# A change to a kernel

A Trainium2 kernel in Tile. Each change is traced through the code before it is run; then its result is given, and at the end why.

## The inputs

From the reference program:

~~~python
D_MODEL = 1024
BATCH = 1
SEQ = 256
DEPTH = 2
ATT_HEADS = 4
ATT_DIM = 64
ATT_QK = ATT_HEADS * 2 * ATT_DIM
ATT_WIDTH = ATT_HEADS * 2 * ATT_DIM
ROT_DIM = ATT_DIM // 4
ROPE_THETA = 500000.0
Q_BLOCK = 128
GDN_HEADS = 4
GDN_DK = 128
GDN_DV = 128
GDN_WIDTH = GDN_HEADS * GDN_DV
GDN_CONV_CH = 2 * GDN_HEADS * GDN_DK + GDN_WIDTH
CONV_K = 4
GDN_CHUNK = 64
IN_COLS = 2 * ATT_QK + ATT_WIDTH + GDN_CONV_CH + GDN_WIDTH + 2 * GDN_HEADS + 2 * D_MODEL
D_FF = 2816
N_EXPERTS = 8
TOP_K = 2
D_EXPERT = 3584
MOE_BLOCK = 256
NORM_EPS = 1e-6
MAX_POS_OFFSET = 4096
kernel_name = 'hybrid_diffattn_gdn_moe_block'
~~~

The reference program's inputs, by name, type and shape:

~~~text
x: float32 [1, 256, 1024]
positions: int32 [1, 256]
norm_mix_w: float32 [2, 1024]
w_in: float32 [2, 1024, 5640]
q_norm_w: float32 [2, 64]
k_norm_w: float32 [2, 64]
lam_vec: float32 [2, 4, 64]
subln_w: float32 [2, 128]
conv_w: float32 [2, 4, 1536]
a_log: float32 [2, 4]
dt_bias: float32 [2, 4]
gdn_norm_w: float32 [2, 128]
w_branch_a: float32 [2, 512, 1024]
w_branch_b: float32 [2, 512, 1024]
w_out: float32 [2, 1024, 1024]
norm_ffn_w: float32 [2, 1024]
ffn_w_gate_up: float32 [1, 1024, 5632]
ffn_w_down: float32 [1, 2816, 1024]
router_w: float32 [1, 1024, 8]
router_b: float32 [1, 8]
moe_w_gate_up: float32 [1, 8, 1024, 7168]
moe_w_down: float32 [1, 8, 3584, 1024]
~~~

## The kernel

This version passes the check below. Parts that the changes do not touch are left out, as marked.

~~~python
import math
from contextlib import ExitStack
import numpy as np
import concourse.bass as bass
import concourse.bacc as bacc
import concourse.tile as tile
from concourse import mybir
from concourse.bass_utils import run_bass_kernel_spmd
F32 = mybir.dt.float32
F32R = mybir.dt.float32r
I32 = mybir.dt.int32
AF = mybir.ActivationFunctionType
ALU = mybir.AluOpType
AX = mybir.AxisListType
P = 128
S = 256
NB = S // P
D = 1024
KD = D // P
DEPTH = 2
NRAW = 5
# ... lines 22 to 25 left out
UNIT = 2048
# ... lines 27 to 31 left out
D_EXP = 3584
# ... lines 33 to 36 left out
K_TRI, K_IOTA, K_JLT, K_ROPE, K_TOK, K_KEPT = 0, 256, 384, 448, 456, 460
# ... lines 38 to 42 left out
def few(q):
    return RANKS[q] >= 5
def shape_constants():
# ... lines 46 to 53 left out
    c[:, K_ROPE:K_ROPE + 8] = np.float32(ROPE_THETA) ** (-np.arange(0, 16, 2, dtype=np.float32) / np.float32(16))
    c[:, K_TOK:K_TOK + 4] = np.arange(P)[:, None] + np.array([0, P, S, 0])
    c[:, K_POS:K_POS + 8] = RANKS
    c[:, K_POS + 8:K_POS + 16] = [HALF if few(i) else P for i in range(N_EXP)]
# ... lines 58 to 65 left out
class Even:
    def __init__(self, pool, small):
        self.pool, self.small = pool, small
    def tile(self, shape, dtype, past=0, **kw):
        n = math.prod(shape[1:])
        if past:
            return self.pool.tile([shape[0], n + 128], dtype, **kw)[:, past:past + n].rearrange("p (a b) -> p a b", a=shape[1])
        return (self.small if n % 64 else self.pool).tile(shape, dtype, **kw)
def build(ctx, tc, nc, A, out, upto=99):
    whp = hp = None
    PSUM = bass.MemoryType.PSUM
    cp = Even(ctx.enter_context(tc.tile_pool(name="cp", bufs=1)), ctx.enter_context(tc.tile_pool(name="cs", bufs=1)))
    rawp = ctx.enter_context(tc.tile_pool(name="rawp", bufs=NRAW))
    cb = ctx.enter_context(tc.tile_pool(name="cb", bufs=1))
    V, T, G, SC = nc.vector, nc.tensor, nc.gpsimd, nc.scalar
    x = cp.tile([P, NB, D], F32, name="x")
    ident = cp.tile([P, P], F32, name="ident")
    nc.sync.dma_start(x[:, 0, :], A["x"][0, 0:P, :])
    nc.sync.dma_start(ident, A["ident"])
    nc.sync.dma_start(x[:, 1, :], A["x"][0, P:S, :])
    K = cp.tile([P, K_KEPT], F32, name="K")
    tri = K[:, K_TRI:K_TRI + 256]
    ones = K[:, K_TRI + 128:K_TRI + 256]
# ... lines 89 to 123 left out
    def split(raw_ap, shape, name):
        h = whp.tile(shape, F32R, tag="wh", name=f"wh_{name}")
        lo = whp.tile(shape, F32R, tag="wl", name=f"wl_{name}")
        n = shape[1] // pieces[0]
        for i in range(pieces[0]):
            q = slice(i * n, (i + 1) * n)
            SC.copy(h[:, q], raw_ap[:, q])
            V.tensor_tensor(lo[:, q], raw_ap[:, q], h[:, q], op=ALU.subtract)
        return h, lo
    def block(tag, name, shape=(P, UNIT), dtype=F32):
        return cb.tile(list(shape), dtype, tag=tag, name=name)
    ring, nraw, halves = [None] * NRAW, [0], [2]
    def load(src):
        tag = ring[nraw[0] % len(ring)]
        nraw[0] += 1
        name = f"raw{nraw[0]}"
        if tag is None:
            raw = rawp.tile([P, UNIT], F32, tag="raw", name=name)
        else:
            raw = block(tag, name)
        n = UNIT // halves[0]
# ... lines 145 to 148 left out
    class Parts:
        PLACES = dict(cv=[("c0", 0), ("c0", 512)], cs=[("c0", 1024), ("c0", 1536)], qt0=[("c1", 0)], qt1=[("c1", 1024)],
                      av=[("c2", 0)], Ti=[("c2", 1024)], pr_=[("c3", 0), ("c3", 768)], hna0=[("c3", 1536)], hna1=[("c4", 1152)],
                      M=[("c4", 0)], ra=[("c4", 1664)], rb=[("c4", 1792)], rc_=[("c4", 1920)], E0=[("c5", 0)],
                      vn=[("c5", 1024)], Si=[("c6", 0)], E1=[("c6", 1024)], N1=[("c6", 1536)],
                      X0=[("c7", 0)], X1=[("c7", 512)], Nb0=[("c7", 1024)], Nb1=[("c7", 1536)])
        def __init__(self, pool, l):
            self.pool, self.turns = pool, {}
            self.blocks = {f"c{i}": block(f"c{i}", f"blk{l}{i}") for i in range(8)}
        def tile(self, shape, dtype, name, tag=None, **kw):
            tag = tag or name
            if tag not in self.PLACES:
                return self.pool.tile(shape, dtype, name=name, tag=tag, **kw)
            i = self.turns.get(tag, 0)
            self.turns[tag] = i + 1
            where, o = self.PLACES[tag][i % len(self.PLACES[tag])]
            v = self.blocks[where][0:shape[0], o:o + math.prod(shape[1:])]
            dims = "abcd"[:len(shape) - 1]
            return v.rearrange(f"p ({' '.join(dims)}) -> p {' '.join(dims)}", **dict(zip(dims, shape[1:])))
    def weight_cols(w, u0, nk, name):
        subs = []
        for u in range(nk // 4):
            raw = load(w[u0 + u]).rearrange("p (k n) -> p k n", k=4)
            for s in range(2):
                h, lo = split(raw[:, 2 * s:2 * s + 2, :], [P, 2, 512], f"{name}_{u}_{s}")
                subs.append((4 * u + 2 * s, h, lo))
        return subs
    def weight_rows(w, u, name):
        raw = load(w[u]).rearrange("p (k n) -> p k n", k=2)
        return [split(raw[:, s, :], [P, D], f"{name}_{s}") for s in range(2)]
    class Stream:
# ... lines 180 to 183 left out
        def load_to(self, n):
            while len(self.raws) < min(n, len(self.units)):
                c, u = self.units[len(self.raws)]
                self.raws.append(load(c["w"][c["u0"] + u]).rearrange("p (k n) -> p k n", k=4))
        def split_to(self, n):
            while len(self.subs) < min(n, 2 * len(self.units)):
                i = len(self.subs)
                self.load_to(i // 2 + 1 + NRAW)
                c, u = self.units[i // 2]
                raw = self.raws[i // 2][:, 2 * (i % 2):2 * (i % 2) + 2, :]
                self.subs.append(split(raw, [P, 2, 512], f"{c['name']}_{u}_{i % 2}"))
        def run(self, done, now):
            i = 0
            for c in self.chunks:
# ... lines 198 to 201 left out
                if c["held"]:
                    self.split_to(i + nk // 2)
                    for b in range(NB):
                        o = ps[b].rearrange("p a s -> p (a s)")
                        bs = slice(b * P, (b + 1) * P)
                        for k in range(nk):
                            wh, wl = (w[:, k % 2, :] for w in self.subs[i + k // 2])
                            mm(o, ah[:, k, bs], wh, k == 0, False)
                            mm(o, ah[:, k, bs], wl, False, False)
                            mm(o, al[:, k, bs], wh, False, k == nk - 1)
                            yield 0.645
                    i += nk // 2
                for s in range(0 if c["held"] else nk // 2):
                    self.split_to(i + 3)
                    wh, wl = self.subs[i]
                    i += 1
                    for t in range(4):
                        if tok:
# ... lines 220 to 223 left out
                            mm(o, ah[:, k, bs], wh[:, t // 2, :], first, False)
                            mm(o, ah[:, k, bs], wl[:, t // 2, :], False, False)
                            mm(o, al[:, k, bs], wh[:, t // 2, :], False, last)
                        else:
                            o = ps[t // 2][:, t % 2, :]
                            q = slice(t * P, (t + 1) * P)
                            for kk in range(2):
                                k = 2 * s + kk
                                first, last = k == 0, k == nk - 1
                                mm(o, wh[:, kk, q], ah[:, k, :], first and t % 2 == 0, False)
                                mm(o, wh[:, kk, q], al[:, k, :], False, False)
# ... lines 235 to 238 left out
    def interleave(chains, stream):
        done, now = {}, [0.0]
        live = [[g(done, now), 0.0, None] for g in chains]
        fill = stream.run(done, now)
        while live or fill is not None:
            for st in live:
                if st[2] is not None and st[2] in done:
                    st[1], st[2] = done[st[2]], None
                if st[2] is None and st[1] <= now[0]:
                    try:
                        r = next(st[0])
# ... lines 250 to 258 left out
            else:
                if fill is not None:
                    try:
                        r = next(fill)
# ... lines 263 to 268 left out
    def mm(o, lhsT, rhs, start, stop):
        T.matmul(o, lhsT, rhs, start=start, stop=stop)
    def wstat(subs, act, nt, ps, nk):
        ah, al = act
        for k0, wh, wl in subs:
            for t in range(nt):
                o = ps[t // 2][:, t % 2, :]
                cs_ = slice(t * P, (t + 1) * P)
                for kk in range(2):
                    k = k0 + kk
                    first, last = k == 0, k == nk - 1
                    mm(o, wh[:, kk, cs_], ah[:, k, :], first and t % 2 == 0, False)
                    mm(o, wh[:, kk, cs_], al[:, k, :], False, False)
# ... lines 282 to 305 left out
    def turn_x(kp):
        ps = psb([P, 2, S], "pnt")
        for b in range(NB):
            for i in range(2):
                k = 2 * kp + i
                T.transpose(ps[:, i, b * P:(b + 1) * P], x[:, b, k * P:(k + 1) * P], ident)
        return ps
    def turned(pool, w, name, past=0):
        if past:
            both = pool.tile([P, 2 * KD, S], F32R, past=past, tag="hh", name=f"hh_{name}")
            hh, hl = both[:, 0:KD, :], both[:, KD:2 * KD, :]
# ... lines 317 to 328 left out
    def scales(pool):
# ... lines 330 to 333 left out
        for b in range(NB):
            mm(pr[:, b * P:(b + 1) * P], rc[:, b:b + 1].to_broadcast([P, P]), ident, True, True)
# ... lines 336 to 346 left out
    def attention_constants(mp):
# ... lines 348 to 366 left out
        TWO_PI = 2.0 * math.pi
        c1 = 6.28125
        c2 = float(np.float32(np.round((TWO_PI - c1) * 2.0 ** 21) / 2.0 ** 21))
        c3 = float(np.float32(TWO_PI - c1 - c2))
        MAGIC = 12582912.0
        for i, (off, add) in enumerate(((0.25, math.pi / 2), (0.0, 0.0))):
            n = cp.tile([P, NB, 8], F32, name=f"n{i}")
            V.tensor_scalar(n, ang, 1.0 / TWO_PI, off, op0=ALU.mult, op1=ALU.add)
# ... lines 375 to 377 left out
            V.scalar_tensor_tensor(r, n, -c1, ang, op0=ALU.mult, op1=ALU.add)
            V.scalar_tensor_tensor(r, n, -c2, r, op0=ALU.mult, op1=ALU.add)
            V.scalar_tensor_tensor(r, n, -c3, r, op0=ALU.mult, op1=ALU.add)
# ... lines 381 to 384 left out
    def mixer(l, mp):
# ... lines 386 to 425 left out
        def square_sums(src, name):
# ... lines 427 to 429 left out
            for b in range(NB):
                for h in range(HEADS):
                    mm(ps[:, b, h:h + 1], sq[:, h, b * P:(b + 1) * P], ones[:, 0:1], True, True)
            return ps
        def head_norm(b, po, bank, extra, name):
# ... lines 435 to 444 left out
            on = mp.tile([P, HEADS, P], F32, name="on", **tmp)
            V.tensor_tensor(on, po, r[:, :, None].to_broadcast([P, HEADS, P]), op=ALU.mult)
            def turn():
                pt_ = bank([P, HEADS, P], "pont")
                for h in range(HEADS):
                    T.transpose(pt_[:, h, :], on[:, h, :], ident)
                return pt_
            return turn
        def gdn_pre(done, now):
# ... lines 454 to 464 left out
            for b in range(NB):
                T.transpose(pb2[:, b, :], bT[:, b * P:(b + 1) * P], ident[0:16, 0:16])
# ... lines 467 to 495 left out
            mm(pgc[:, 1, :], ones, gg[:, 0, :], True, False)
# ... lines 497 to 499 left out
            for hh in range(2):
                pr = psb([P, 2, S], "pr")
                for i in range(2):
                    h = 2 * hh + i
                    for b in range(NB):
                        mm(pr[:, i, b * P:(b + 1) * P], gc[:, b, h:h + 1].to_broadcast([P, P]), ident, True, True)
# ... lines 506 to 529 left out
        idb = ident[:, None, :].to_broadcast([P, HEADS, P])
# ... lines 531 to 600 left out
        def gdn_post(done, now):
            yield "cv"
            for b in range(NB):
                pv = psb([P, HEADS, P], "pv")
                for h in range(HEADS):
                    T.transpose(pv[:, h, :], vT[:, h, b * P:(b + 1) * P], ident)
# ... lines 607 to 644 left out
            for b, turn in enumerate((turn0, turn1)):
                pt_ = turn()
# ... lines 647 to 674 left out
        def attention(done, now):
            yield "ak"
            for b in range(NB):
# ... lines 678 to 691 left out
                for m in range(2):
                    ptq = psc([P, HEADS, P], "ptq")
                    for h in range(HEADS):
                        T.transpose(ptq[:, h, :], qt[b][:, m, 2 * h:2 * h + 2, :].rearrange("p a d -> p (a d)"), ident)
# ... lines 696 to 725 left out
            def turn(h, pr_):
                pat = psc([P, NB, S], "pat")
                for b in range(NB):
                    for kb in range(b + 1):
                        T.transpose(pat[:, kb, b * P:(b + 1) * P], pr_[:, 0, (b + kb) * P:(b + kb + 1) * P], ident)
                V.tensor_copy(aT[h // 2][:, h % 2, 0, :], pat[:, 0, :])
                V.tensor_copy(aT[h // 2][:, h % 2, 1, P:S], pat[:, 1, P:S])
            pr = scores(0)
            for h in range(HEADS):
# ... lines 735 to 740 left out
                turn(h, pr)
# ... lines 742 to 745 left out
            turns = []
            for b in range(NB):
# ... lines 748 to 752 left out
                turns.append(head_norm(b, po[b], psc, None, "a"))
# ... lines 754 to 756 left out
            for b in range(NB):
                pt_ = turns[b]()
# ... lines 759 to 809 left out
        def chunk(name, w, u0, nk, a, tok, evict, lat, need=None, held=False):
            return dict(name=name, w=w, u0=u0, nk=nk, act=a, tok=tok, evict=evict, lat=lat, need=need, held=held)
# ... lines 812 to 818 left out
        stream = Stream([
# ... lines 820 to 835 left out
            chunk("wo1", wo, 2, KD, Late(mg, "h", "l"), True, out_evict(1), 0.0, held=True),
# ... lines 837 to 846 left out
    def ffn(l, fp):
# ... lines 848 to 858 left out
        def down(c, ah, al):
            w2 = weight_rows(wd, c, f"fd{c}")
            steps = [(s, n, b) for s in range(2) for n in range(2) for b in range(NB)]
            if 2 * c + 1 == nff - 1:
                steps.sort(key=lambda t: t[1:])
            for s, n, b in steps:
                wh, wl = w2[s]
                first, last = c + s == 0, 2 * c + s == nff - 1
                bs, ns = slice(b * P, (b + 1) * P), slice(512 * n, 512 * (n + 1))
                mm(po[b][n], ah[:, s, bs], wh[:, ns], first, False)
                mm(po[b][n], ah[:, s, bs], wl[:, ns], False, False)
                mm(po[b][n], al[:, s, bs], wh[:, ns], False, last)
        pend = None
        for c in range(nff // 2):
            pg, pu = [bank(f"pf{i}") for i in range(2)]
            wstat(weight_cols(wg, 2 * c, KD, f"fg{c}"), act, 4, [pg, pu], KD)
            gt = fp.tile([P, 2, S], F32, tag="gt", bufs=2, name="gt")
            up = fp.tile([P, 2, S], F32, tag="up", bufs=2, name="up")
            V.tensor_tensor(gt, pg, rB, op=ALU.mult)
            SC.activation(gt, gt, AF.Silu)
            V.tensor_tensor(up, pu, rB, op=ALU.mult)
            V.tensor_tensor(gt, gt, up, op=ALU.mult)
            ah = fp.tile([P, 2, S], F32R, tag="ah", bufs=3, name="ah")
            al = fp.tile([P, 2, S], F32R, tag="al", bufs=3, name="al")
            SC.copy(ah, gt)
            V.tensor_tensor(al, gt, ah, op=ALU.subtract)
            if pend:
                down(*pend)
            pend = (c, ah, al)
        down(*pend)
        with tc.high_priority():
            for n in range(2):
                for b in range(NB):
                    xs = x[:, b, 512 * n:512 * (n + 1)]
                    V.tensor_tensor(xs, xs, po[b][n], op=ALU.add)
    def moe(l, ep, wp, dram, over):
        NS, E = P, N_EXP
        nch = D_EXP // 512
        def pin(ins):
            return tc.keep_in_program_order(ins)
        class Weights:
            def __init__(self, srcs, name, ahead=False):
                self.srcs, self.name, self.ahead = srcs, name, ahead
                self.raws, self.his, self.los = [], [], []
            def hi(self, n):
                while len(self.his) < min(n, len(self.srcs)):
                    i = len(self.his)
                    raw = load(source(*self.srcs[i]))
                    if self.ahead and i == 0:
# ... lines 908 to 914 stand in the diff
            def lo(self, n):
                while len(self.los) < min(n, len(self.srcs)):
# ... lines 917 to 924 stand in the diff
                    if i or not self.ahead:
# ... lines 926 to 933 stand in the diff
        def source(name, q, u):
            if number[q] is None:
                number[q] = nc.values_load(who[0:1, q:q + 1], engines=[mybir.EngineType.SP], min_val=0, max_val=E - 1)
            return A[name][number[q], u]
        def sources(order):
            srcs, prev = [], []
            for q, c in order:
                srcs += [("moe_w_gate_up", q, u + i) for u in (2 * c, 14 + 2 * c) for i in range(2)] + prev
                prev = [("moe_w_down", q, 2 * c + i) for i in range(2)]
            return srcs + prev
        def both(many, little, start, end):
            at = {start + round(i * (end - start) / (len(little) - 1)): v for i, v in enumerate(little)}
# ... lines 946 to 952 stand in the diff
            todo, taken = {}, set()
# ... lines 954 to 970 stand in the diff
        W.lo(1)
        with tc.high_priority():
            wn = ep.tile([P, D], F32, tag="hTe", bufs=2, name="wn")
            nc.scalar.dma_start(wn, A["norm_moe"].partition_broadcast(P))
            V.tensor_scalar(wn, wn, math.sqrt(D), None, op0=ALU.mult)
            rw = ep.tile([P, KD, E], F32, name="rw")
            nc.scalar.dma_start(rw, A["router_w"].rearrange("p (k n) -> p k n", k=KD))
            wc = cols[:, V_FFN + 8 * l:V_FFN + 8 * l + 8]
            V.scalar_tensor_tensor(rw, rw, math.sqrt(D), wc[:, :, None].to_broadcast([P, KD, E]), op0=ALU.mult, op1=ALU.mult)
            kp = ep.tile([P, 3 * E], F32, name="kp")
            nc.scalar.dma_start(kp, A["consts"][:, K_POS:K_COLS])
            hT = ep.tile([P, KD, S], F32, tag="hTe", bufs=2, name="hTr")
            xs = [ep.tile([P, D], F32, tag=("xs0", "hTf")[b], name=f"xs{b}") for b in range(NB)]
            pl = [psc([P, E], f"pl{b}", b) for b in range(NB)]
            ss = ep.tile([P, NB, 2], F32, name="nss")
            a = ep.tile([P, NB], F32, name="nra")
            r = ep.tile([P, NB], F32, name="nr")
            work = ep.tile([P, 512], F32, tag="eup", name="work")
            gt, eq = (work[:, i * NB * E * E:(i + 1) * NB * E * E].rearrange("p (b e j) -> p b e j", b=NB, e=E) for i in range(2))
            rank, lg, ex = (work[:, 2 * NB * E * E + i * NB * E:2 * NB * E * E + (i + 1) * NB * E].rearrange("p (b e) -> p b e", b=NB)
                            for i in range(3))
            sel = ep.tile([P, NB, E], F32, name="sel")
            slot0 = ep.tile([P, NB, 1], F32, name="slot0")
            iota0 = work[:, 384:512]
            iota = K[:, K_IOTA:K_IOTA + P]
            G.tensor_copy(iota0, iota)
            jlt = K[:, K_JLT:K_JLT + 64].rearrange("p (e j) -> p e j", e=E)
            slot = ep.tile([P, NB, E], F32, name="slot")
            def scores(b, n):
                ns = slice(512 * n, 512 * (n + 1))
                ps = psb([P, 4, P], "pnt")
                for i in range(4):
                    T.transpose(ps[:, i, :], x[:, b, (4 * n + i) * P:(4 * n + i + 1) * P], ident)
# ... lines 1004 to 1008 left out
            def choose(b):
# ... lines 1010 to 1018 left out
                V.tensor_reduce(rank[:, b, :], gt[:, b], axis=AX.X, op=ALU.add)
                V.tensor_scalar(sel[:, b, :], rank[:, b, :], 1.5, None, op0=ALU.is_lt)
                pc = psa([P, E], "pc")
                for i in range(b):
                    mm(pc, ones, sel[:, i, :], i == 0, False)
                mm(pc, tri[:, 0:P], sel[:, b, :], b == 0, True)
                V.tensor_tensor(slot0[:, b, :], sel[:, b, 0:1], pc[:, 0:1], op=ALU.mult)
                V.tensor_tensor(slot[:, b, :], sel[:, b, :], pc, op=ALU.mult)
                for n in range(2):
                    ns = slice(512 * n, 512 * (n + 1))
                    SC.activation(xs[b][:, ns], xs[b][:, ns], AF.Copy, scale=r[:, c])
            def weigh(b, n):
                ns = slice(512 * n, 512 * (n + 1))
                (G, V)[n].tensor_tensor(xs[b][:, ns], x[:, b, ns], wn[:, ns], op=ALU.mult)
            for b in range(NB):
                scores(b, 0)
                weigh(b, 0)
            for b in range(NB):
                scores(b, 1)
                weigh(b, 1)
                choose(b)
        gate = ep.tile([P, NB, E], F32, name="gate")
        slotp = ep.tile([P, NB, E], F32, name="slotp")
        iota2 = ep.tile([P, P], F32, name="iota2")
        halves2 = ep.tile([P, HALF], F32, name="halves2")
        for i in range(2):
            G.tensor_copy(iota2[:, HALF * i:HALF * (i + 1)], iota[:, 0:HALF])
        G.tensor_tensor(halves2, ident[:, 0:HALF], ident[:, HALF:P], op=ALU.add)
        held = ep.tile([P, NB, E, 3], F32, name="held")
        xd = dram.tile([S, D], F32, name="xd")
        acc = dram.tile([S + P, D], F32, name="acc")
        for b in range(NB):
            nc.scalar.dma_start(xd[b * P:(b + 1) * P, :], xs[b])
        cint = ep.tile([P, 1], I32, name="cint")
# ... lines 1053 to 1059 stand in the diff
            pin(V.tensor_scalar(cnt[:, 1, 0:1], cnt[:, 0, 0:1], float(S + 1), None, op0=ALU.add))
            cj, ce = cnt[:, 1, None, :].to_broadcast([P, E, E]), cnt[:, 1, :, None].to_broadcast([P, E, E])
            pin(V.tensor_tensor(eq[:, 0], cj, ce, op=ALU.is_equal))
            pin(V.tensor_tensor(gt[:, 0], cj, ce, op=ALU.is_gt))
            pin(V.tensor_tensor(eq[:, 0], eq[:, 0], jlt, op=ALU.mult))
            pin(V.tensor_tensor(gt[:, 0], gt[:, 0], eq[:, 0], op=ALU.add))
            pin(V.tensor_reduce(cnt[:, 1], gt[:, 0], axis=AX.X, op=ALU.add))
            at = ep.tile([P, E, E], F32, name="at")
            ranks, most_, numbers = (kp[:, 8 * i:8 * i + 8] for i in range(3))
            pin(V.tensor_tensor(at, cnt[:, 1, None, :].to_broadcast([P, E, E]), ranks[:, :, None].to_broadcast([P, E, E]), op=ALU.is_equal))
            def placed(out, v):
                n = v.shape[1]
                pin(V.tensor_tensor(gt[:, 0:n], at[:, None].to_broadcast([P, n, E, E]), v[:, :, None, :].to_broadcast([P, n, E, E]), op=ALU.mult))
                pin(V.tensor_reduce(out, gt[:, 0:n], axis=AX.X, op=ALU.add))
            placed(cnt[:, 1:2], numbers[:, None])
            pin(V.tensor_copy(who, cnt[:, 1]))
            placed(cnt[:, 1:2], cnt[:, 0:1])
            pin(V.tensor_tensor(cnt[:, 1], cnt[:, 1], most_, op=ALU.subtract))
            cmax = ep.tile([P, 1], F32, name="cmax")
# ... lines 1079 to 1084 stand in the diff
            pin(SC.activation(ex, ex, AF.Exp))
            pin(V.scalar_tensor_tensor(ex, slot, 0.0, ex, op0=ALU.is_gt, op1=ALU.mult))
            pin(V.tensor_reduce(mx, ex, axis=AX.X, op=ALU.add))
            pin(V.reciprocal(mx, mx))
            pin(V.tensor_tensor(ex, ex, mx[:, :, None].to_broadcast([P, NB, E]), op=ALU.mult))
            placed(gate, ex)
            placed(slotp, slot)
            pin(V.tensor_copy(held[:, :, :, 0], K[:, K_TOK:K_TOK + 2, None].to_broadcast([P, NB, E])))
            pin(V.memset(held[:, :, :, 1], 1.0))
            pin(V.tensor_copy(held[:, :, :, 2], gate))
        def experts(off):
            sl, xt = slotp, xs
            if off:
                sl = ep.tile([P, NB, E], F32, name="slot2")
                for b in range(NB):
                    V.tensor_tensor(sl[:, b, :], slotp[:, b, :], kp[:, 8:16], op=ALU.subtract)
                xt = [ep.tile([P, D], F32, tag=("xs0", "hTf")[b], name=f"xt{b}") for b in range(NB)]
                for b in range(NB):
                    nc.sync.dma_start(xt[b], xd[b * P:(b + 1) * P, :])
            order = [v for q in range(E) for v in one(q)] if off else mixed
            ws = Weights(sources(order), "o") if off else W
            used = [0]
# ... lines 1107 to 1113 stand in the diff
                V.tensor_copy(ri[:, 0:1], rows[:, 0:1])
                empty = K[:, K_TOK + 2:K_TOK + 3]
                V.tensor_tensor(rows[:, 1:2], rows[:, 1:2], empty, op=ALU.mult)
                V.tensor_tensor(rows[:, 0:1], rows[:, 0:1], rows[:, 1:2], op=ALU.subtract)
                V.tensor_tensor(ri[:, 1:2], rows[:, 0:1], empty, op=ALU.add)
                return ri, rows
            def gather(e):
                GM = ep.tile([P, NB, NS], F32, tag="GM", bufs=1, name="GM")
                early, half = not off and e == 0, not off and few(e)
# ... lines 1123 to 1143 stand in the diff
                                    mm(pg_[:, i], xt[b][:, (kq + i) * P:(kq + i + 1) * P], GM[:, b], b + i == 0, b + i == NB + 2)
# ... lines 1145 to 1151 stand in the diff
            def mp(o, lhsT, rhs, start, stop):
                pin(T.matmul(o, lhsT, rhs, start=start, stop=stop))
            def products(o, parts, wh, wl, first, last):
                if len(parts) == 1:
                    mp(o, parts[0], wh, first, False)
                    mp(o, parts[0], wl, False, last)
                else:
                    mp(o, parts[0], wh, first, False)
                    mp(o, parts[0], wl, False, False)
                    mp(o, parts[1], wh, False, last)
            def gu(hTe, half, name):
                ps = psa([P, 512], f"p{name}")
                for u in range(2):
                    wh, wl = unit(4)
                    for kk in range(4):
                        k = 4 * u + kk
                        parts = [hTe[:, k].rearrange("p a s -> p (a s)")] if half else [hTe[:, k, 0, :], hTe[:, k, 1, :]]
                        products(ps, parts, wh[:, kk, :], wl[:, kk, :], k == 0, k == KD - 1)
                return ps
            def down(e, c, act, py):
                steps = [(i, r, n) for i in range(2) for r in range(2) for n in range(2)]
                if e == E - 1 and c == nch - 1:
                    steps.sort(key=lambda t: t[2])
                ws2 = {}
                for i, r, n in steps:
                    if i not in ws2:
                        ws2[i] = unit(2)
                    wh, wl = ws2[i]
                    f = 4 * c + 2 * i + r
                    ns = slice(512 * n, 512 * (n + 1))
                    products(py[n], [a[:, 2 * i + r, :] for a in act], wh[:, r, ns], wl[:, r, ns], f == 0, f == D_EXP // P - 1)
            def add_rows(rows, half, py):
                ri, w = rows
# ... lines 1185 to 1187 left out
                n = HALF if half else P
                for r in range(0, P, n):
                    G.indirect_dma_start(out=acc[:, :], out_offset=bass.IndirectOffsetOnAxis(ap=ri[0:n, 1:2], axis=0),
                                         in_=ys[r:r + n, :], in_offset=None, compute_op=ALU.add)
            def turned_one_hot(GMe):
                pgt = psb([P, S], "pgt")
                for b in range(NB):
                    pin(T.transpose(pgt[:, b * P:(b + 1) * P], GMe[:, b, :], ident))
                GT = over.tile([P, S], F32R, tag="GT", bufs=1, name="GT")
                pin(V.tensor_copy(GT, pgt))
                return GT
            def scatter(e, GT, py):
                for n in range(2):
                    ns = slice(512 * n, 512 * (n + 1))
                    yh = ep.tile([P, 512], F32R, tag="egt" if e == E - 1 and n == 0 else "eah", bufs=1, name="yh")
                    yl = ep.tile([P, 512], F32R, tag="eup" if e == E - 1 and n == 0 else "eal", bufs=1, name="yl")
                    SC.copy(yh, py[n])
                    V.tensor_tensor(yl, py[n], yh, op=ALU.subtract)
                    for b in range(NB):
                        pso = psb([P, 512], "pso")
                        mm(pso, GT[:, b * P:(b + 1) * P], yh, True, False)
                        mm(pso, GT[:, b * P:(b + 1) * P], yl, False, True)
                        V.scalar_tensor_tensor(x[:, b, ns], pso, gate[:, b, e:e + 1], x[:, b, ns],
                                               op0=ALU.mult, op1=ALU.add)
                        if e == E - 1:
                            write(b, n)
            with tc.high_priority():
                have = gather(0)
            ws.hi(1 if off else 4)
            ws.lo(1 if off else 2)
            with tc.high_priority():
                have = {0: have()}
            if not off:
# ... lines 1221 to 1227 stand in the diff
                if c == nch - 1:
                    if st["rows"]:
                        add_rows(st["rows"], st["half"], st["py"])
                    else:
                        scatter(e, st["GT"], st["py"])
                    if not off and e == E - 2:
                        for b in range(NB):
                            nc.gpsimd.dma_start(x[:, b, :], acc[b * P:(b + 1) * P, :])
            states, turns = {}, {}
            for v, (e, c) in enumerate(order):
                if c == 0:
                    hTe, GMe, rows = have.pop(e)
                    half = not off and few(e)
                    if off or e == E - 1:
# ... lines 1242 to 1252 stand in the diff
                pin(SC.activation(g, pg_, AF.Copy if st["half"] else AF.Silu))
                pu_ = gu(st["hTe"], st["half"], f"u{e}")
                if st["half"]:
                    up = ep.tile([P, 512], F32, tag="eup", bufs=1, name="eup")
                    pin(SC.copy(up, pu_))
                else:
                    pin(V.tensor_tensor(g, pu_, g, op=ALU.mult))
                for what, q in ([("get", e + 1)] if c == 1 else [("turn", e + 1)] if c == 4 else []) if off else todo.get(v, []):
# ... lines 1261 to 1267 stand in the diff
                    pt_ = psb([P, 2, 4, HALF], "pef")
                    for i, r in enumerate((g, up)):
                        for t in range(4):
                            pin(T.matmul(pt_[:, i, t, :], r[:, t * P:(t + 1) * P], halves2, start=i + t == 0, stop=i + t == 4))
                    sg = ep.tile([P, 4, HALF], F32, tag="eup", bufs=1, name="esg")
                    pin(SC.activation(sg, pt_[:, 0], AF.Silu))
                    pin(V.tensor_tensor(sg, pt_[:, 1], sg, op=ALU.mult))
                    a2 = ep.tile([P, 4, 2, HALF], F32R, tag="ea2", bufs=1, name="ea2")
                    def parts(a2=a2, sg=sg):
                        pin(SC.copy(a2[:, :, 0, :], sg))
                        pin(V.tensor_tensor(a2[:, :, 1, :], sg, a2[:, :, 0, :], op=ALU.subtract))
                    later.append(parts)
                    act = [a2.rearrange("p t a s -> p t (a s)")]
                else:
                    pt_ = psb([P, 4, NS], "pet")
                    for t in range(4):
                        pin(T.transpose(pt_[:, t, :], g[:, t * P:(t + 1) * P], ident))
                    act = [ep.tile([P, 4, NS], F32R, tag=t, bufs=1, name=t) for t in ("eah", "eal")]
                    pin(SC.copy(act[0], pt_))
                    pin(V.tensor_tensor(act[1], pt_, act[0], op=ALU.subtract))
                if c == 0:
                    if st["half"]:
                        st["py"] = [psa([P, 512], "pya"), psb([P, 512], "pyb")]
                    else:
                        st["py"] = [psc([P, 512], f"py{n}", n) for n in range(2)]
                pend.append((st, e, c, act))
                if c == (0 if off else nch - 2) and (off or e == E - 1):
                    st["GT"] = turned_one_hot(st["GM"])
            finish()
        experts(0)
        most = nc.values_load(cint[0:1, 0:1], min_val=0, max_val=S)
        with tc.If(most > NS):
            experts(NS)
    with ExitStack() as early:
        hp = Even(early.enter_context(tc.tile_pool(name="hp", bufs=1)), None)
        whp = early.enter_context(tc.tile_pool(name="whp", bufs=4))
        whp.tile([P, BESIDE], F32, tag="beside", bufs=1, name="beside")
        def beside(pool, small):
            pool.tile([P, 128 - BESIDE], F32, tag="beside", name="beside")
            return Even(pool, small)
        if upto >= 1:
            with tc.tile_pool(name="mp0", bufs=1) as mp, tc.tile_pool(name="ms0", bufs=1) as ms:
                pieces[0] = 2
                mixer(0, Parts(beside(mp, ms), 0))
        if upto >= 2:
            with tc.tile_pool(name="fp0", bufs=1) as fp, tc.tile_pool(name="fs0", bufs=1) as fs:
                pieces[0] = 1
                ffn(0, Even(fp, fs))
        if upto >= 3:
            with tc.tile_pool(name="mp1", bufs=1) as mp, tc.tile_pool(name="ms1", bufs=1) as ms:
                pieces[0] = 2
                mixer(1, Parts(beside(mp, ms), 1))
    if upto >= 4:
# ... lines 1321 to 1327 stand in the diff
    if upto < 4:
        for n in range(2):
            for b in range(NB):
                write(b, n)
def program(arrays, upto=99):
    nc = bacc.Bacc("TRN2", target_bir_lowering=False, num_devices=1)
    A = {k: nc.dram_tensor(k, a.shape, mybir.dt.from_np(a.dtype), kind="ExternalInput").ap() for k, a in arrays.items()}
    out = nc.dram_tensor("out", (1, S, D), F32, kind="ExternalOutput").ap()
    with tile.TileContext(nc, schedule_with_timeline_sim=True) as tc, ExitStack() as ctx:
        build(ctx, tc, nc, A, out, upto)
    return nc
def host_arrays(inputs):
    f = {k: np.asarray(v) for k, v in inputs.items()}
    def col_units(w):
        k, n = w.shape
        t = w.reshape(k // 512, 4, P, n // 512, 512).transpose(3, 0, 2, 1, 4)
        return t.reshape(-1, P, UNIT)
    def row_units(w):
        return w.reshape(-1, 2, P, D).transpose(0, 2, 1, 3).reshape(-1, P, UNIT)
    def small(w):
        return w.reshape(KD, P, 8).transpose(1, 0, 2).reshape(P, KD * 8)
    def stack(ws):
        return np.ascontiguousarray(np.stack(ws))
    a = {"x": np.ascontiguousarray(f["x"]), "consts": shape_constants(), "ident": np.eye(P, dtype=np.float32)}
    w_in = f["w_in"]
    a["w_in"] = stack([col_units(np.concatenate([w[:, :C_BETA], w[:, C_GA:]], axis=1)) for w in w_in])
    a["w_in8"] = stack([small(w[:, C_BETA:C_GA]) for w in w_in])
    for n in ("w_branch_a", "w_branch_b", "w_out"):
        a[n] = stack([col_units(w) for w in f[n]])
    w = f["ffn_w_gate_up"][0].reshape(D, 2, D_FF // 256, 256).transpose(0, 2, 1, 3).reshape(D, 2 * D_FF)
    a["ffn_w_gate_up"] = np.ascontiguousarray(col_units(w))
    a["ffn_w_down"] = np.ascontiguousarray(row_units(f["ffn_w_down"][0]))
    a["router_w"] = np.ascontiguousarray(small(f["router_w"][0]))
    a["moe_w_gate_up"] = stack([col_units(w) for w in f["moe_w_gate_up"][0]])
    a["moe_w_down"] = stack([row_units(w) for w in f["moe_w_down"][0]])
    a["positions"] = np.ascontiguousarray(f["positions"][0].reshape(NB, P).T)
    vec = [f["norm_mix_w"], f["norm_ffn_w"], f["conv_w"], f["subln_w"], f["gdn_norm_w"]]
    a["vec"] = np.ascontiguousarray(np.concatenate([v.reshape(-1, P) for v in vec]).T)
# ... lines 1366 to 1374 left out
~~~

## The check

Each version is built for the chip and then run in the instruction-level simulator with its race detector on. The run must end, and the outputs must be finite and agree with the reference within bounds. A version can fail by a data race, a semaphore race, a deadlock, NaN or inf, wrong values, a read of memory that it has not written, or a refusal by the build. The simulator fills memory that was never written with NaN and refuses most reads of bytes that still belong to an earlier tile. Tile gives a tile its slot at its first write; tiles of one tag take their slots in the order in which the code first writes them, while other ready work may be reordered; a deadlock over slots is found when the kernel is built.

## Change 1, to the kernel above

~~~diff
--- before.py
+++ after.py
@@ -908,7 +908,10 @@
                         h = block("c6", f"wh_{self.name}{i}", dtype=F32R)
                         SC.copy(h, raw)
                     else:
-                        h = wp.tile([P, UNIT], F32R, tag="wh", bufs=4, name=f"wh_{self.name}{i}")
+                        if i % 5 == 4:
+                            h = block("c4", f"wh_{self.name}{i}", dtype=F32R)
+                        else:
+                            h = wp.tile([P, UNIT], F32R, tag="wh", bufs=4, name=f"wh_{self.name}{i}")
                         pin(SC.copy(h, raw))
                     self.raws.append(raw)
                     self.his.append(h)
@@ -917,8 +920,8 @@
                     i = len(self.los)
                     self.hi(i + 1)
                     raw, h = self.raws[i], self.his[i]
-                    if i % 3 == 0:
-                        w = block("c7", f"wl_{self.name}{i}", dtype=F32R)
+                    if i % 2 == 0:
+                        w = block(("c7", "c5")[i // 2 % 2], f"wl_{self.name}{i}", dtype=F32R)
                     else:
                         w = wp.tile([P, UNIT], F32R, tag="wl", bufs=2, name=f"wl_{self.name}{i}")
                     ins = V.tensor_tensor(w, raw, h, op=ALU.subtract)
@@ -926,8 +929,8 @@
                         pin(ins)
                     self.los.append(w)
             def take(self, i):
-                self.hi(i + 4)
-                self.lo(i + 3)
+                self.hi(i + 5)
+                self.lo(i + 4)
                 return self.his[i], self.los[i]
         who = ep.tile([P, E], I32, name="who")
         number = [0] + [None] * (E - 1)
@@ -946,7 +949,7 @@
             many = iter(many)
             return [at[v] if v in at else next(many) for v in range(len(at) + E * nch - len(little))]
         one = lambda q: [(q, c) for c in range(nch)]
-        mixed = both(*(sum([one(q) for q in range(E) if few(q) == f], []) for f in (False, True)), 3, E * nch - 3)
+        mixed = both(*(sum([one(q) for q in range(E) if few(q) == f], []) for f in (False, True)), 5, E * nch - 3)
         begin = {q: mixed.index((q, 0)) for q in range(E)}
         end = {q: mixed.index((q, nch - 1)) for q in range(E)}
         def plan():
@@ -954,17 +957,18 @@
             prev = {}
             for q in range(E):
                 prev[q] = max([p for p in range(q) if few(p) == few(q)], default=None)
-            for q in sorted(range(1, E), key=lambda q: begin[q]):
+            for q in sorted(range(1, E), key=lambda q: (not few(q), begin[q])):
                 first = 1 if prev[q] is None else end[prev[q]] if few(q) else begin[prev[q]] + 1
                 for turn in range(begin[q] - 1, first - 1, -1):
-                    get = max(turn - 2, 1)
-                    if turn > get and not taken & set(range(get, turn)):
+                    get = max(turn - 3, 2)
+                    if turn > get + 1 and not taken & set(range(get, turn)):
                         break
                 else:
                     raise AssertionError(q)
                 taken |= set(range(get, turn))
                 todo.setdefault(turn, []).insert(0, ("turn", q))
-                todo.setdefault(get, []).append(("get", q))
+                todo.setdefault(get, []).append(("places", q))
+                todo.setdefault(get + 1, []).append(("get", q))
             return todo
         todo = plan()
         W = Weights(sources(mixed), "e", True)
@@ -1053,7 +1057,7 @@
         def gates():
             pcn = psb([P, E], "pcn")
             for b in range(NB):
-                mm(pcn, ones, sel[:, b, :], b == 0, b == NB - 1)
+                pin(T.matmul(pcn, ones, sel[:, b, :], start=b == 0, stop=b == NB - 1))
             cnt = ep.tile([P, 2, E], F32, name="cnt")
             pin(V.tensor_copy(cnt[:, 0], pcn))
             pin(V.tensor_copy(cnt[:, 1], cnt[:, 0]))
@@ -1079,6 +1083,7 @@
             pin(V.tensor_reduce(cmax, cnt[:, 1], axis=AX.X, op=ALU.max))
             pin(V.tensor_scalar(cmax, cmax, float(P), None, op0=ALU.add))
             pin(V.tensor_copy(cint, cmax))
+            yield
             mx = ep.tile([P, NB], F32, name="mx")
             pin(V.tensor_reduce(mx, lg, axis=AX.X, op=ALU.max))
             pin(V.tensor_tensor(ex, lg, mx[:, :, None].to_broadcast([P, NB, E]), op=ALU.subtract))
@@ -1107,7 +1112,7 @@
             def places(e, GM):
                 ph = psb([P, 3], "pheld")
                 for b in range(NB):
-                    mm(ph, GM[:, b], held[:, b, e, :], b == 0, b == NB - 1)
+                    pin(T.matmul(ph, GM[:, b], held[:, b, e, :], start=b == 0, stop=b == NB - 1))
                 rows = ep.tile([P, 3], F32, tag="rows", bufs=4, name="rows")
                 V.tensor_copy(rows, ph)
                 ri = ep.tile([P, 2], I32, tag="ri", bufs=4, name="ri")
@@ -1123,21 +1128,21 @@
                 for b in range(NB):
                     place = slot0[:, b, :] if early else sl[:, b, e:e + 1]
                     V.tensor_tensor(GM[:, b], iota0 if early else iota2 if half else iota, place.to_broadcast([P, NS]), op=ALU.is_equal)
-                xg = rows = None
-                if not off and e:
+                def get():
                     rows = places(e, GM)
                     xg = ep.tile([P, D], F32, tag="xs0", name="xg")
                     n = HALF if half else P
                     G.indirect_dma_start(out=xg[0:n, :], out_offset=None, in_=xd[:, :],
                                          in_offset=bass.IndirectOffsetOnAxis(ap=rows[0][0:n, 0:1], axis=0))
-                def turn():
+                    return lambda: turn(xg, rows)
+                def turn(xg=None, rows=None):
                     n = HALF if half else P
                     hs = ep.tile([P, KD, 2, n], F32R, tag="hTf" if half else "hTe", bufs=1 if half else 2, name="hTe")
                     for kq in range(0, KD, 4):
                         pg_ = psb([P, 4, n], "pgat")
                         if xg is not None:
                             for i in range(4):
-                                T.transpose(pg_[:, i], xg[0:n, (kq + i) * P:(kq + i + 1) * P], ident[0:n, 0:n])
+                                pin(T.transpose(pg_[:, i], xg[0:n, (kq + i) * P:(kq + i + 1) * P], ident[0:n, 0:n]))
                         else:
                             for b in range(NB):
                                 for i in range(4):
@@ -1145,7 +1150,7 @@
                         pin(SC.copy(hs[:, kq:kq + 4, 0, :], pg_))
                         pin(V.tensor_tensor(hs[:, kq:kq + 4, 1, :], pg_, hs[:, kq:kq + 4, 0, :], op=ALU.subtract))
                     return hs, GM, rows
-                return turn
+                return turn if off or not e else get
             def unit(k):
                 used[0] += 1
                 return [w.rearrange("p (k n) -> p k n", k=k) for w in ws.take(used[0] - 1)]
@@ -1221,7 +1226,7 @@
                 for b in range(NB):
                     pin(nc.scalar.dma_start(acc[b * P:(b + 1) * P, :], x[:, b, :]))
                 pin(nc.scalar.dma_start(acc[S:S + P, :], x[:, 0, :]))
-            pend, later = [], []
+            pend, later, order_ = [], [], gates()
             def finish():
                 st, e, c, act = pend.pop()
                 down(e, c, act, st["py"])
@@ -1242,11 +1247,11 @@
                         rows = None
                     states[e] = dict(hTe=hTe, GM=GMe, rows=rows, half=half)
                 st = states[e]
-                if not off and v == 1:
-                    gates()
-                if not off and v == 1:
+                if not off and v == 4:
                     st["rows"] = places(e, st["GM"])
                 pg_ = gu(st["hTe"], st["half"], f"g{e}")
+                if not off and v < 2:
+                    next(order_, None)
                 while later:
                     later.pop()()
                 g = ep.tile([P, 512], F32, tag="egt", bufs=1, name="egt")
@@ -1261,7 +1266,7 @@
                     if what == "turn" and q < E:
                         have[q] = turns.pop(q)()
                     elif q < E:
-                        turns[q] = gather(q)
+                        turns[q] = gather(q) if q not in turns else turns[q]()
                 if pend:
                     finish()
                 if st["half"]:
@@ -1321,7 +1326,7 @@
         with tc.tile_pool(name="wp", bufs=1) as wp, tc.tile_pool(name="over", bufs=1) as over, tc.tile_pool(name="ep", bufs=1) as ep, \
                 tc.tile_pool(name="es", bufs=1) as es, \
                 tc.tile_pool(name="dram", bufs=1, space=bass.MemoryType.DRAM) as dram:
-            ring[:] = ["c3", "c1", "c2", "c0", "c4", "c5", "c6"] + [None] * NRAW
+            ring[:] = ["c3", "c1", "c2", "c0", "c6"] + [None] * NRAW
             nraw[0] = 0
             over.tile([P, 128], F32, name="over")
             moe(1, Even(ep, es), wp, dram, over)
~~~

### Trace

1. The hunks, in the diff's order.
 - `hi`: every fifth high part goes to block tag `c4`; the others stay on `wh` (4 slots).
 - `lo`: even low parts alternate between `c7` and `c5`; odd ones go to `wl` (2 slots).
 - `take`: one unit further ahead for both parts.
 - `mixed`: the first small expert moves from visit 3 to visit 5.
 - `plan`: small experts are placed first; each expert has three stages, "places", "get" and "turn".
 - `gates`: its matmul is pinned, and a `yield` makes it a generator.
 - `places`: its matmul is pinned (PSUM `pheld`, tags `rows` and `ri`).
 - `gather`: split into the GM write, `get` (places plus indirect DMA) and `turn`; the transposes are pinned.
 - `experts`: `order_ = gates()`, advanced at visits 0 and 1; `places(0)` moves from visit 1 to visit 4.
 - dispatch: `turns[q] = gather(q) if q not in turns else turns[q]()`.
 - `ring`: loses `c4` and `c5`, leaving five blocks and five raw slots.

2. High parts. `h0` is in `c6`, `h1`, `h2`, `h3` in `wh`, `h4` in `c4`, `h5` in the fourth `wh` slot, and `h6` takes the slot of `h1`. `h6` is written in `take(2)`, after the matmuls of unit 1. `h9` takes `c4` from `h4` in `take(5)`, and `h10` takes the slot of `h5` in `take(6)`. In general `h(n)` needs unit n-5 and is written in `take(n-4)`, so every wait points back in the code.

3. Low parts. `l0` is in `c7`, `l2` in `c5`, `l4` in `c7`; `l1` and `l3` fill `wl`. `l4` is written in `take(1)` and needs unit 0; `l5` is written in `take(2)` and needs unit 1. `l(n)` needs unit n-4 and comes in `take(n-3)`. The same direction holds to the end, where `min(n, len(self.srcs))` stops both loops.

4. The ring and `c6`. Loads 0 to 4 take `c3`, `c1`, `c2`, `c0`, `c6`. Load 4 is now written in `take(0)`, before the matmuls of unit 0 that read `h0`, which also sits in `c6`. Can that close a cycle? The DMA of load 4 and the pinned `SC.copy` into `h4` wait for the unit 0 matmuls. Those need `h0`, `l0` and the `hs` copies, whose ACT and DVE writes come earlier in the code; `lo(4)` in `take(0)` reads only raws 0 to 3. With the order kept per engine there is no cycle. The implementation of `tc.keep_in_program_order` is not printed, so this rests on that reading.

5. `gates` as a generator. `if not off and v < 2: next(order_, None)` runs the part through `cint` at visit 0, and the part that writes `held`, `gate` and `slotp` at visit 1. `who` is written in the first part. The load of the first unit of visit 5 has index 4 + 4·6 = 28, and is written in `take(24)`, during visit 4, after `who`. `slotp` is read from visit 2 on, `held` from visit 3 on. In the `off` pass the generator is created and never advanced, while its values already stand.

6. The plan, by hand. `both` starts the small experts at 5 and ends at 53. With three small experts of seven visits (21 visits; RANKS is in left-out lines) the step is 48/20 = 2.4, which gives positions 5, 7, 10, 12, 15, 17, 19, then 22 for the second and 39 for the third. Whatever the RANKS, the first small expert, called f1 here, begins at visit 5 and is the first that the sorted loop takes.
 For f1, `first = 1` and `turn = 4`; `get = max(4 - 3, 2) = 2`. `4 > 3` holds and `taken` is empty, so the loop breaks at once. Thus `todo[2]` has ("places", f1), `todo[3]` has ("get", f1) and `todo[4]` has ("turn", f1).
 The second: `turn = 21`, `get = 18`. The third: 38 and 35. The second large expert begins at 9, so `turn = 8`, `get = 5`. The next begins at 21; 20 and 19 clash at 18, and 18 with 15 fits. No assertion shows on these trips.

7. The GM tile. `GM = ep.tile([P, NB, NS], F32, tag="GM", bufs=1, name="GM")` has one slot for all experts. `gather(0)` writes it before the visits. Its readers are the gather matmuls in `turn` for expert 0 and, now, `st["rows"] = places(e, st["GM"])` under `v == 4`. At visit 4 the visit is still (0, 4), since positions 0 to 4 all go to expert 0, so that `st["GM"]` is expert 0's tile.

8. Does a later GM come before that last read? At visit 2, `gather(f1)` writes a new GM through `V.tensor_tensor(GM[:, b], ...)`. This first write needs the only slot, hence the release of expert 0's GM, which depends on all its accessors, the matmul at visit 4 among them. That alone is a wait on later code, and it could be met if PE reached visit 4 without the new GM.

9. Can PE reach it? At visit 3 the dispatch calls `turns[f1]()`, which is `get`, which calls `places(f1, GM)`. That issues `pin(T.matmul(ph, GM[:, b], held[:, b, e, :], ...))` on PE, reading the new GM. The matmul of `places(0)` at visit 4 is pinned on the same engine by the same line and stands later in the code, so it may not pass the one of visit 3. The cycle is:
 - DVE write of GM(f1) waits for the release of GM(0);
 - the release waits for the PE matmul of `places(0)` at visit 4;
 - that matmul is held behind the pinned PE matmul of `places(f1)` at visit 3;
 - that one waits for the DVE write of GM(f1).
 No line breaks it, since `bufs=1` stands and both calls are pinned.

10. The earlier order, for comparison. With the old start of 3, f1 had `turn = 2` and `get = 1`; `places(0)` ran at the head of visit 1 and the gather in the dispatch further down the same visit. GM(0) had its last read before GM(f1)'s first write, so one slot sufficed.

11. Other places. The `rows` and `ri` tags have four slots each and so are no tighter here. `xg` in tag `xs0` takes its slot from `xs0`, whose readers (the DMA to `xd` and expert 0's gather) come before visit 0. `turn if off or not e else get` gives expert 0 its `turn` directly, so `have()` returns the triple; in the `off` pass the two-stage dispatch also ends in `turn`.

12. Weighing. The GM cycle does not depend on timing: it follows from one slot, the position 5, and two pinned matmuls, on every schedule. The `c6` question of step 4 is weaker and would have the same outcome. The forecast is a deadlock over the GM slot, found when the kernel is built, before any value is computed.

Verdict before the run: it deadlocks (chance of passing: 4 in 100).

### Result

The version deadlocked.

~~~text
DeadlockException: Deadlock detected!
Tile raw33_7850 (needed by I-7851, InstDMACopy from kernel.py::146) is waiting for a slot of tag 'c2' of pool 'cb' (bufs=1); all of that tag's slots are held by raw23_7596.
Tile raw34_7864 (needed by I-7865, InstDMACopy from kernel.py::146) is waiting for a slot of tag 'c0' of pool 'cb' (bufs=1); all of that tag's slots are held by raw24_7614.
Tile raw35_7881 (needed by I-7882, InstDMACopy from kernel.py::146) is waiting for a slot of tag 'c6' of pool 'cb' (bufs=1); all of that tag's slots are held by raw25_7647.
Tile raw28_7721 (needed by I-7722, InstDMACopy from kernel.py::146) is waiting for a slot of tag 'raw' of pool 'rawp' (bufs=5); all of that tag's slots are held by raw18_7489, raw19_7511, raw20_7529, raw26_7665, raw27_7703.
Tile GM_7508 (needed by I-7509, InstTensorTensor from kernel.py::1130) is waiting for a slot of tag 'GM' (without tag= or offset=, a tile's tag is its name) of pool 'ep' (bufs=1); all of that tag's slots are held by GM_7137.
If the tiles on a line above must be live at the same time, raise bufs= for their tag or give some of them another tag.
  line 1377, in kernel: nc = program(arrays)
  line 1341, in program: with tile.TileContext(nc, schedule_with_timeline_sim=True) as tc, ExitStack() as ctx:
~~~

## Trying a fix

Step 9 found it: `GM_7508`, first written by I-7509 at line 1130, waits for the one `GM` slot, held by `GM_7137`, expert 0's tile. The `raw` lines are likely its backlog. A repair must put `places(0)` before visit 2's dispatch; that spends no memory, unlike `bufs=2`.

~~~diff
--- before.py
+++ after.py
@@ -1248,5 +1248,5 @@
                     states[e] = dict(hTe=hTe, GM=GMe, rows=rows, half=half)
                 st = states[e]
-                if not off and v == 4:
+                if not off and v == 2:
                     st["rows"] = places(e, st["GM"])
                 pg_ = gu(st["hTe"], st["half"], f"g{e}")
~~~

At the head of visit 2, `places(0)` reads expert 0's GM before that visit's dispatch writes the next one, so the release waits only on earlier code. `held` is complete from visit 1. At most four `rows` tiles are live in the hand-worked plan, as many as the slots. No tile grows. The risk left is a fault behind this one, in the left-out lines or the shifted weight blocks; the message shows loading well past step 4's `c6` question. Chance of passing: 83 in 100.

The patched version passed the check.

The run confirms that placing `places(0)` ahead of visit 2's dispatch cures the fault for the check; the patched version was not run on a chip. It gives up two of the three visits by which the change delayed that read. The try's "A repair must put `places(0)` before visit 2's dispatch" is too strong: a second GM slot (`bufs=2`) would also break the cycle, if the space allows, which no run tested.

## Why change 1 failed

The deciding rule comes from the check's text: a tile gets its slot at its first write. With one slot, that write waits until the earlier tile's last reader is done. Before the change, `places` for expert 0 stood at the head of visit 1, and the first small expert's GM was written in that visit's dispatch, so the wait pointed back in the code. With `v == 2` it does so again.

On a chip. The build stops while the instructions are being ordered, so no program exists and nothing reaches a chip.

The trace in hindsight. Steps 6 to 9 decided it, and they hold: `todo[2]` for the new GM against the read at `v == 4`, with one slot. Of step 9's cycle the message names only the two GM tiles and the waiting write, I-7509. The held `raw18_7489` suggests a shorter link: its subtract comes in `take(14)`, after the GM write, so DVE work pinned behind that point likely stood still already in visit 2. The doubt of step 4 about `c6` is settled for this build, since the patched version keeps that use. Step 6's three small experts rest on left-out RANKS, but the placing of the first at visit 5 does not. Steps 4 and 9 and the shorter link all rest on the unprinted `tc.keep_in_program_order`; step 9 does not say so.

To carry over. When a change moves a tile's last read, or the first write of the tile that takes its slot, list both by visit and by place within the visit. If the read stands later in the code, check that nothing it needs, through data, slots or kept order, waits for that write.
